# A change to a kernel

A Trainium2 kernel in raw Bass. Each change is traced through the code before it is run; then its result is given, and at the end why.

## The inputs

From the reference program:

~~~python
D_MODEL = 1024
BATCH = 1
SEQ = 256
DEPTH = 4
CTX_LEN = 256
GRID_W = 64
N_MIXERS = 4
QBLOCK = 128
ROPE_THETA = 10000.0
NORM_EPS = 1e-6
LN_EPS = 1e-5
N_MOD = 6
A_HEADS = 16
A_KV_HEADS = 4
A_HEAD_DIM = 64
B_HEADS = 8
B_HEAD_DIM = 64
C_HEADS = 4
C_KEY_DIM = D_MODEL // 2
C_VAL_DIM = D_MODEL
C_GATE_RANK = 16
C_GATE_NORMALIZER = 16.0
C_CHUNK = 64
D_HEADS = 16
D_HEAD_DIM = 64
WIN_R = 8
WIN_C = 16
FF_DIM = 2816
CONV_W = 3
DEEPNORM_ALPHA = (2 * DEPTH) ** 0.25
DEEPNORM_BETA = (8 * DEPTH) ** -0.25
kernel_name = "hybrid_diffusion_interleaved_block"
~~~

The reference program's inputs, by name, type and shape:

~~~text
x: float32 [1, 256, 1024]
c: float32 [1, 1024]
ctx: float32 [1, 256, 1024]
c_ctx: float32 [1024]
mod_w: float32 [4, 1024, 6144]
mod_b: float32 [4, 6144]
ln1_g: float32 [4, 1024]
ln1_b: float32 [4, 1024]
ffn_w_up: float32 [4, 1024, 5632]
ffn_conv_w: float32 [4, 3, 5632]
ffn_conv_b: float32 [4, 5632]
ffn_w_down: float32 [4, 2816, 1024]
ln2_g: float32 [4, 1024]
ln2_b: float32 [4, 1024]
a_w_qkv: float32 [1, 1024, 1536]
a_q_norm: float32 [1, 64]
a_k_norm: float32 [1, 64]
a_w_o: float32 [1, 1024, 1024]
b_w_qkv: float32 [1, 1024, 3072]
b_lambda_q1: float32 [1, 64]
b_lambda_k1: float32 [1, 64]
b_lambda_q2: float32 [1, 64]
b_lambda_k2: float32 [1, 64]
b_subln: float32 [1, 128]
b_w_o: float32 [1, 1024, 1024]
c_w_in: float32 [1, 1024, 3104]
c_w_gate_fwd: float32 [1, 16, 512]
c_b_gate_fwd: float32 [1, 512]
c_w_gate_bwd: float32 [1, 16, 512]
c_b_gate_bwd: float32 [1, 512]
c_norm: float32 [1, 256]
c_w_o: float32 [1, 1024, 1024]
d_w_qkv: float32 [1, 1024, 3072]
d_rpb: float32 [1, 16, 15, 31]
d_w_o: float32 [1, 1024, 1024]
~~~

## The kernel

This version passes the check below. Parts that the changes do not touch are left out, as marked.

~~~python
import functools
import math
from collections import namedtuple
from contextlib import ExitStack
import numpy as np
import concourse.bass as bass
import concourse.mybir as mybir
f32, f32r = mybir.dt.float32, mybir.dt.float32r
ACT, ALU = mybir.ActivationFunctionType, mybir.AluOpType
AX = mybir.AxisListType.X
P = 128
D, DEPTH = 1024, 4
CTX, LAT = 256, 256
T = CTX + LAT
DT = D // P
FF = 2816
FT = FF // P
GRID_W = 64
# ... lines 19 to 27 left out
R_LAYER = 256
# ... lines 29 to 35 stand in the diff
MAPS, TURN = 5, 3
SLAB = 1024
NB = 512
# ... lines 39 to 45 left out
def constants():
# ... lines 47 to 58 left out
    pair = i % 32
# ... lines 60 to 67 stand in the diff
    window = np.tile(np.where(col_in, 0.0, -1e30).astype(np.float32)[::-1], (2, 1))
# ... lines 69 to 72 left out
class Count:
    def __init__(self, sem):
        self.sem, self.n = sem, 0
    def up(self, ins, by=1):
# ... lines 77 to 86 stand in the diff
    return [m for m in range(48) if 4 + m * (2 * FT - 4) // 48 == 2 * j + k] if i + 1 < layers else []
def qkv_tiles(i):
    return list(range(8, 16)) + list(range(8)) if i == 3 else list(range(16))
Event = namedtuple("Event", "dt cols part last")
def halves(st):
    return [slice(CTX, T)] if st // 2 == DEPTH - 1 else [slice(0, CTX), slice(CTX, T)]
def make_events(st):
    if len(halves(st)) == 1:
        return [Event(dt, halves(st)[0], None, dt == DT - 1) for dt in range(DT)]
    whole = 4 if st % 2 == 0 else 7
# ... lines 97 to 163 stand in the diff
        def place(name, shape, dt=f32, at=None):
            size = int(np.prod(shape[1:])) * mybir.dt.size(dt)
            offset = top[0] if at is None else at[0]
            (top if at is None else at)[0] += (size + 63) // 64 * 64
            return nc.alloc_sbuf_tensor_at(name, list(shape), dt, offset=offset)
        xn = place("xn", [P, DT, T])
        h_hi, h_lo = place("h_hi", [P, DT, T], f32r), place("h_lo", [P, DT, T], f32r)
        raw = [place(f"slab_raw{s}", [P, SLAB]) for s in range(SLOTS)]
        whi = [place(f"slab_hi{s}", [P, SLAB], f32r) for s in range(SLOTS)]
        wlo = [place(f"slab_lo{s}", [P, SLAB], f32r) for s in range(SLOTS)]
        swap_at, rotary_at = [top[0] + 4 * K_SWAP], [top[0] + 4 * K_COS]
        cst = place("cst", [P, K_N])
# ... lines 176 to 178 left out
        prm = place("prm", [P, DEPTH * R_LAYER])
        k_endT, scores = place("k_endT", [P, CH], at=prm_at), place("scores", [P, CH], at=prm_at)
        modT = [place(f"modT{s}", [P, N_MOD * DT, 2]) for s in range(2)]
# ... lines 182 to 192 stand in the diff
        res_t = [place(f"res_t{s}", [P, T], at=work) for s in range(2)]
# ... lines 194 to 204 left out
        at = [arena]
# ... lines 206 to 208 left out
        at = [arena]
        g_hi, g_lo = place("g_hi", [P, FT, T], f32r, at=at), place("g_lo", [P, FT, T], f32r, at=at)
        hb = [place(f"hb{s}", [P, 2, CTX], at=at) for s in range(2)]
        at = [arena]
# ... lines 213 to 218 left out
        at = [own]
# ... lines 220 to 223 left out
        at = [own]
# ... lines 225 to 227 left out
        at = [own]
        bias = place("bias", [P, D_HEADS, 6 * GRID_W], at=at)
        window = place("window", [P, GRID_W], at=at)
        at = [arena + 4 * (16 * T + 4 * D)]
# ... lines 232 to 247 left out
        at = [arena]
# ... lines 249 to 251 left out
        bank = [nc.alloc_psum_tensor(f"bank{b}", [P, NB], f32) for b in range(8)]
        LN_SUM, LN_SQ, MOD_ACC, MOD_T = bank[4], bank[5], bank[6], bank[7]
        def sem(name):
            return ctx.enter_context(nc.semaphore(name))
        loaded = [sem(f"slab_loaded{s}") for s in range(SLOTS)]
        s_hi, s_lo, s_used = sem("slab_hi_ready"), sem("slab_lo_ready"), sem("slab_used")
# ... lines 258 to 265 stand in the diff
            "residual_added", "sum_added", "squared", "squares_added", "stats_full",
            "mean_ready", "var_ready", "rstd_ready", "centred", "xn_ready"))
        s_cond_z, s_x1 = sem("cond_cleared"), sem("latents_modulated")
        s_x0, s_part, s_res = sem("input_turned"), sem("context_projected"), sem("context_residual_scaled")
        s_hf = sem("h_modulated")
        s_hhi, s_hlo = sem("h_hi_ready"), sem("h_lo_ready")
        s_tap1, s_tap2, s_silu, s_gmul, s_ghi, s_glo = (sem(n) for n in (
            "conv_centre_tap", "conv_left_tap", "silu_done", "gated", "g_hi_ready", "g_lo_ready"))
        s_dve, s_act = sem("dve_step"), sem("act_step")
        s_kd, s_window = sem("keys_doubled"), sem("bias_masked")
        s_lam_p, s_lam_d, s_lam_e, s_gains = (sem(n) for n in (
            "lambda_products", "lambda_dots", "lambda_exps", "gains_ready"))
        s_outf, s_outt, s_outv, s_out = sem("out_scaled"), sem("out_transposed"), sem("out_copied"), sem("out_stored")
        att = {}
        for i in (0, 1, 3):
            att[i] = {n: sem(f"{n}_{i}") for n in (
                "qk_ready", "swapped", "score_full", "biased", "context_copied", "negmax", "exped", "p_ready", "p_turned",
                "pt_ready", "pv_full", "o_hi", "o_lo")}
            if i < 2:
                att[i].update({n: sem(f"{n}_{i}") for n in ("squared_h", "ss_full", "rs_ready", "o_normed")})
        att[2] = {n: sem(f"gla_{n}") for n in (
# ... lines 287 to 289 left out
        block = ctx.enter_context(nc.Block())
# ... lines 291 to 297 stand in the diff
            return [s for s in ((0, slice(0, CTX)), (1, slice(CTX, T))) if s[1].start < c.stop and c.start < s[1].stop]
        events = [make_events(st) for st in range(2 * layers)]
        def slab_range(st, e):
            i, ev = st // 2, events[st][e]
            if st % 2 == 0:
                return at_slab["wo", i][ev.dt], at_slab["wo", i][ev.dt] + 1
            return at_slab["down", i][ev.dt], at_slab["down", i][ev.dt] + 3
# ... lines 305 to 324 left out
        def gain(st):
# ... lines 326 to 329 left out
            return prm[:, r:r + DT], prm[:, r + DT:r + 2 * DT]
        def mod(st, which):
# ... lines 332 to 340 stand in the diff
            if kind == "v":
                _, name, c, q = s
                return a[name][0, 4 * q * P:(4 * q + 4) * P, c:c + 256].rearrange("(k p) c -> p k c", p=P), 4
            if kind == "up":
                _, i, c = s
# ... lines 346 to 353 stand in the diff
            n = (A_HEADS, B_HEADS, 0, D_HEADS)[i]
# ... lines 355 to 372 left out
        def half(ap, l, right_half):
# ... lines 374 to 376 left out
        def _(sp):
# ... lines 378 to 399 stand in the diff
                    if table < 12:
                        par, r = table // 6, table % 6
                        sp.dma_start(bias[64 * par:64 * par + 64, :, GRID_W * r:GRID_W * r + GRID_W],
# ... lines 403 to 410 stand in the diff
        @block.scalar
        def _(act):
            step = Count(s_act)
            act.dma_start(small_row[:], a["small"]).then_inc(s_small, 16)
            rounded = [0]
            def split(n):
                if n >= n_slabs:
# ... lines 418 to 429 stand in the diff
            def modulate(st, p, pr):
# ... lines 431 to 465 left out
            def scaled(st, fg, e):
# ... lines 467 to 480 left out
                ins.then_inc(s_res if ev.part == 0 else s_free["act"], 1)
            def residual(st, fg):
# ... lines 483 to 485 left out
                whole = sum(x.part is None for x in ev)
                for e in range(whole):
                    splits_to(slab_range(st, e)[1] - 1 + AHEAD)
# ... lines 489 to 496 stand in the diff
                    return
                end = slab_range(st, len(ev) - 1)[1]
                for e in range(whole, DT):
                    splits_to(min(slab_range(st, e)[1] - 1 + AHEAD, end - 1))
# ... lines 501 to 538 left out
            def qkv_norm_rope(n, fg):
# ... lines 540 to 545 left out
                for ft in range(10):
# ... lines 547 to 549 left out
                    act.wait_ge(s_used, n)
                    if ft >= 2:
                        act.wait_ge(S["ss_full"], ft - 1)
# ... lines 553 to 561 stand in the diff
                    n += 1
# ... lines 563 to 569 left out
            def qkv_plain(i, n, fg):
                S = att[i]
                for ft in range(16):
# ... lines 573 to 576 left out
                    dst = qk[:, tile, :]
# ... lines 578 to 585 left out
            def attention(i):
                S, U = att[i], attention_units(i)
# ... lines 588 to 598 left out
                for u in range(len(U) + TURN + 7):
# ... lines 600 to 614 left out
                    if 0 <= u - TURN < len(U):
# ... lines 616 to 622 left out
                        slot, block = (w // 2 % 2, w % 2) if i == 1 else (2 * (w // 4 % 2) + w % 2, w // 2 % 2)
# ... lines 624 to 626 left out
                    if i == 1:
                        for stage, lag in enumerate((TURN + 3, TURN + 5, TURN + 6)):
# ... lines 629 to 638 left out
                            else:
# ... lines 640 to 646 stand in the diff
                        act.wait_ge(S["pv_full"], pv_count(w + 1))
                        if i == 0:
                            nc.scalar.activation(h_hi[:, o, :], bank[6 + o % 2][:], ACT.Copy).then_inc(S["o_hi"], 1)
                        else:
                            nc.scalar.activation(h_hi[:, o, c].rearrange("p (r c) -> p r c", c=GRID_W),
                                                 mirrored(bank[6 + o % 2][:, c]), ACT.Copy).then_inc(S["o_hi"], 1)
# ... lines 653 to 738 left out
            def gla():
# ... lines 740 to 762 left out
                for w in range(C_ITEMS):
# ... lines 764 to 775 left out
                    if w % 4 == 3:
# ... lines 777 to 805 stand in the diff
                if i == 0:
# ... lines 807 to 821 left out
                def round_product(j):
                    act.wait_ge(s_gmul, FT * i + 1 + j)
                    nc.scalar.activation(g_hi[:, j, c], g32[j % 2][:, c], ACT.Copy).then_inc(s_ghi, 1)
                for j in range(FT):
# ... lines 826 to 832 stand in the diff
                            conv[k][u][:, c], bank[(fg + 2 * j + k) % 4][:, c], ACT.Identity,
# ... lines 834 to 841 stand in the diff
                        round_product(j - 1)
                round_product(FT - 1)
                residual(st + 1, start["down", i][1])
            for k in range(DT):
                act.wait_ge(s_xn, n_steps(2 * layers, 0, k // 2) + 1)
# ... lines 847 to 850 left out
        def _(dve):
# ... lines 852 to 855 left out
            rounded = [0]
            def split(n):
                if n >= n_slabs:
# ... lines 859 to 877 stand in the diff
                to = modT[i % 2][:].rearrange("p (g b) s -> p g b s", b=4)
                bias_b = prm[:, R_LAYER * i:R_LAYER * i + N_MOD * DT].rearrange("p (g b) -> p g b", b=4)
                for s in range(2):
                    ins = nc.vector.tensor_tensor(to[:, g0:g1, :, s], of[:, g0:g1, :, s], bias_b[:, g0:g1, :], ALU.add)
# ... lines 882 to 922 left out
            def add(st, fg, e):
                ev = events[st][e]
                if ev.part == 0:
                    dve.wait_ge(s_res, context_events_before(st, e) + 1)
                else:
                    dve.wait_ge(s_free["act"], freed[fg + ev.dt][1])
                nc.vector.scalar_tensor_tensor(xn[:, ev.dt, ev.cols], xn[:, ev.dt, ev.cols],
                                               coef[st % 2][:, 4, ev.dt:ev.dt + 1], res_t[e % 2][:, ev.cols],
                                               ALU.mult, ALU.add).then_inc(s_y, 1)
            def add_square(st, e):
# ... lines 933 to 938 left out
                nc.vector.tensor_tensor(acc_q[:, ev.cols], acc_q[:, ev.cols], sq[e % 2][:, ev.cols],
                                        ALU.add).then_inc(s_qsum, 1)
            def residual(st, fg):
# ... lines 942 to 945 left out
                for e in range(whole):
                    splits_to(slab_range(st, e)[1] - 1 + AHEAD)
                    add(st, fg, e)
                    if e:
                        add_square(st, e - 1)
                    if e == 1 and st % 2 and i + 1 < layers:
# ... lines 952 to 963 stand in the diff
                end = slab_range(st, len(ev) - 1)[1]
                for e in range(whole, DT):
                    splits_to(min(slab_range(st, e)[1] - 1 + AHEAD, end - 1))
                    add(st, fg, e)
# ... lines 968 to 1017 left out
            def rope(S, ft, ps, tmp):
# ... lines 1019 to 1023 left out
                nc.vector.tensor_tensor(qk[:, ft, CTX:T], qk[:, ft, CTX:T], tmp[:], ALU.add).then_inc(S["qk_ready"], 1)
            def qkv_norm_rope(n, fg):
# ... lines 1026 to 1031 left out
                for ft in range(10):
                    if ft:
                        split(n + AHEAD)
                    n += 1
                    if ft >= 1:
# ... lines 1037 to 1046 stand in the diff
                v_out(n, fg + 10, 1)
# ... lines 1048 to 1061 left out
            def attention(i):
                S, U = att[i], attention_units(i)
# ... lines 1064 to 1076 left out
                for u in range(len(U) + TURN + 7):
# ... lines 1078 to 1093 left out
                    if 0 <= w < len(U):
# ... lines 1095 to 1103 left out
                        else:
# ... lines 1105 to 1107 left out
                            nc.vector.scalar_tensor_tensor(p1[w % MAPS][:, 0:nk], p2[w % MAPS][:, 0:nk],
                                                           stat[:, 5, w:w + 1], p1[w % MAPS][:, 0:nk],
                                                           ALU.mult, ALU.add).then_inc(S["p_ready"], 1)
                    w = u - TURN - 5
                    if i == 1 and 0 <= w < len(U) and w % per_o == per_o - 1:
                        o = w // per_o
                        dve.wait_ge(S["rs_ready"], o + 1)
                        if o:
# ... lines 1116 to 1122 stand in the diff
                        dve.wait_ge(S["o_hi"], o + 1)
                        lo, source, hi = h_lo[:, o, c], (o32 if i == 1 else bank[6 + o % 2])[:, c], h_hi[:, o, c].bitcast(f32)
                        if i == 3:
                            rows_of = "p (r c) -> p r c"
                            lo, source, hi = lo.rearrange(rows_of, c=GRID_W), mirrored(source), hi.rearrange(rows_of, c=GRID_W)
                        nc.vector.tensor_tensor(lo, source, hi, ALU.subtract).then_inc(S["o_lo"], 1)
# ... lines 1129 to 1257 left out
                head_lo(C_HEADS - 1)
# ... lines 1259 to 1289 stand in the diff
            dve.wait_ge(s_x0, DT)
            for pr in range(PAIRS):
                if pr:
                    dve.wait_ge(s_hlo, h_steps(0, 1, pr - 1) + 1)
                for k in range(2 * pr, 2 * pr + 2):
# ... lines 1295 to 1303 stand in the diff
                if i == 0:
# ... lines 1305 to 1314 left out
                def round_rest(j):
                    dve.wait_ge(s_ghi, FT * i + 1 + j)
                    nc.vector.tensor_tensor(g_lo[:, j, c], g32[j % 2][:, c], g_hi[:, j, c].bitcast(f32),
                                            ALU.subtract).then_inc(s_glo, 1)
                for j in range(FT):
# ... lines 1320 to 1326 stand in the diff
                        ps = bank[(fg + group) % 4][:, c].rearrange(runs, t=LAT)
                        dst = conv[k][u][:, c].rearrange(runs, t=LAT)
                        nc.vector.scalar_tensor_tensor(dst[:, :, 1:LAT], ps[:, :, 0:LAT - 1], prm[:, w:w + 1],
                                                       dst[:, :, 1:LAT], ALU.mult, ALU.add).then_inc(s_tap2, 1)
                        dve.wait_ge(s_tap2, 2 * FT * i + group + 1)
# ... lines 1332 to 1345 stand in the diff
            for q in range(4):
                dve.wait_ge(s_outt, q + 1)
                nc.vector.tensor_copy(out_tok[:, q // 2, NB * (q % 2):NB * (q % 2) + NB], bank[q][:]).then_inc(s_outv, 1)
        @block.gpsimd
        def _(pool):
            def add(st, e):
                ev = events[st][e]
                pool.wait_ge(s_y, events_before(st, e) + 1)
                if e == 0:
                    nc.gpsimd.tensor_copy(acc_s[:, ev.cols], xn[:, 0, ev.cols]).then_inc(s_sum, 1)
                else:
                    pool.wait_ge(s_sum, sums_before(st, e))
                    nc.gpsimd.tensor_tensor(acc_s[:, ev.cols], acc_s[:, ev.cols], xn[:, ev.dt, ev.cols],
                                            ALU.add).then_inc(s_sum, 1)
# ... lines 1360 to 1452 left out
        def _(pe):
# ... lines 1454 to 1459 left out
            def split_ready(n):
                pe.wait_ge(s_hi, n + 1)
                pe.wait_ge(s_lo, n + 1)
# ... lines 1463 to 1495 left out
            def group_free(fg):
# ... lines 1497 to 1513 stand in the diff
                    pe.wait_ge(s_mod_in, part)
                for b in range(4):
                    ins = mm(MOD_T[:, 2 * GROUPS * b:2 * GROUPS * (b + 1)], mod_row[:, b * P:(b + 1) * P], sel,
# ... lines 1517 to 1550 left out
            def qkv_norm_rope(n, fg):
# ... lines 1552 to 1562 left out
                for ft in range(10):
                    if ft == 0:
                        split_ready(n + 1)
                        for k in range(DT):
                            if k % 2 == 0:
                                pe.wait_ge(s_hlo, h_steps(0, 1, k // 2) + 1)
                            for j in range(2):
                                slot, wc = (n + j) % SLOTS, slice(k * P, (k + 1) * P)
                                ins = three(bank[(fg + j) % 4][:], whi[slot][:, wc], wlo[slot][:, wc], h_hi[:, k, :],
                                            h_lo[:, k, :], k == 0, k == DT - 1)
                                if k == DT - 1:
                                    ins.then_inc(s_used, 1)
                    elif ft >= 2:
                        group_free(fg + ft)
                        project(n, bank[(fg + ft) % 4], h_hi, h_lo, slice(0, T), done=s_used)
                    n += 1
                    if ft:
                        squares(ft - 1)
# ... lines 1581 to 1588 stand in the diff
            def qkv_plain(i, n, fg):
# ... lines 1590 to 1599 left out
            def turn(S, ft, fg):
                pe.wait_ge(s_free["act"], freed[fg + ft][1])
# ... lines 1602 to 1604 left out
            def attention(i):
                S, U = att[i], attention_units(i)
# ... lines 1607 to 1635 left out
                for u in range(-1, len(U) + TURN + 4):
# ... lines 1637 to 1640 left out
                    if 0 <= w < len(U):
# ... lines 1642 to 1647 left out
                            ins = nc.tensor.transpose(pb[:, kt * P:kt * P + P], p1[w % MAPS][:, kt * P:kt * P + P], ident)
# ... lines 1649 to 1655 stand in the diff
                        o = w // per_o
# ... lines 1657 to 1664 left out
                    if i != 1 and 0 <= w < len(U) and w % 4 == 2:
                        quad = w // 4
                        hd, s, _ = U[4 * quad]
# ... lines 1668 to 1791 left out
            pe.wait_ge(s_cond, 32)
# ... lines 1793 to 1802 stand in the diff
                    pe.wait_ge(s_rows, 16)
                    for b in range(2):
                        for r in range(4):
                            ins = nc.tensor.transpose(bank[2 + b][:, r * P:r * P + P], rows[:, 4 * b + r, :], ident)
                        ins.then_inc(s_rows_t, 1)
                if g in (1, 2):
                    pe.wait_ge(s_tok, 32)
                    for k in range(4 * g - 4, 4 * g):
                        if k >= 2:
                            pe.wait_ge(s_x0, k - 1)
# ... lines 1813 to 1816 left out
            for i in range(layers):
# ... lines 1818 to 1828 left out
                def out_project(e, done):
                    ev = events[st][e]
                    first = att[i]["o_lo"]
                    project(at_slab["wo", i][ev.dt], bank[(fg + ev.dt) % 4], h_hi, h_lo, ev.cols, done=done,
                            ready=(lambda k: (first, k + 1)) if e == 0 else None)
                whole = sum(ev.part is None for ev in events[st])
# ... lines 1835 to 1844 stand in the diff
                        out_project(e, s_part)
# ... lines 1846 to 1861 left out
                for j in range(FT):
                    for k in range(2):
                        n = at_slab["up", i][2 * j + k]
                        if j >= (2 if whole < DT else 1):
# ... lines 1866 to 1873 stand in the diff
                    project(at_slab["down", i][dt] + q, bank[(fg + dt) % 4], g_hi, g_lo, cc, k0, nk, q == 0, q == 2,
# ... lines 1875 to 1912 left out
    table = _np.concatenate(per_layer, 0)
# ... lines 1914 to 1935 left out
~~~

## The check

Each version is built for the chip and then run in the instruction-level simulator with its race detector on. The run must end, and the outputs must be finite and agree with the reference within bounds. A version can fail by a data race, a semaphore race, a deadlock, NaN or inf, wrong values, a read of memory that it has not written, or a refusal by the build. The simulator fills memory that was never written with NaN and refuses most reads of bytes that still belong to an earlier tile.

## Change 1, to the kernel above

~~~diff
--- before.py
+++ after.py
@@ -29,7 +29,7 @@
 K_ID, K_ONES, K_SWAP, K_HEAD, K_COS, K_SIN, K_EPS, K_MEAN, K_SEL = 0, 128, 256, 384, 512, 768, 1024, 1032, 1160
 K_N = 1184
 GROUPS = 12
-MOD_ROWS = 4 * GROUPS
+TILE = 32
 SLOTS = 4
 AHEAD = SLOTS - 1
 PAIRS = DT // 2
@@ -60,8 +60,9 @@
     k[:, K_COS:K_COS + LAT] = np.cos(ang).T[pair]
     k[:, K_SIN:K_SIN + LAT] = np.sin(ang).T[pair] * np.where(i % HD < 32, -1.0, 1.0)[:, None]
     k[:, K_EPS], k[:, K_EPS + 1], k[:, K_EPS + 2] = NORM_EPS, LN_EPS, 1.0
-    for r in range(MOD_ROWS):
-        k[r, K_SEL + r // 2] = 1.0
+    for j in range(P // TILE):
+        for r in range(2 * GROUPS):
+            k[TILE * j + r, K_SEL + r] = 1.0
     cq = np.arange(GRID_W)
     c0 = np.clip(cq - WIN_C // 2, 0, GRID_W - WIN_C)
     col_in = (cq[None, :] >= c0[:, None]) & (cq[None, :] < c0[:, None] + WIN_C)
@@ -77,10 +78,15 @@
         ins.then_inc(self.sem, by)
         self.n += by
         return self.n
+def mod_groups(part):
+    return ((0, 0, 4), (0, 4, 9), (0, 9, 12))[part] if part < 3 else (part - 2, 0, GROUPS)
+def mod_items(part):
+    i, g0, g1 = mod_groups(part)
+    return [(i, g, h, q) for h in range(2) for g in range(g0, g1) for q in range(2)]
 def mods_after(phase, tile):
     if phase == "qkv":
         return (range(0), range(0, 4))[tile] if tile < 2 else range(2 * tile, 2 * tile + 2)
-    return range(20 + 3 * tile, 23 + 3 * tile) if tile < 4 else range(0)
+    return range(3 * tile, 3 * tile + 3) if tile < 4 else range(0)
 def mod_events(i, part):
     return part + 1 if i == 0 else i + 3
 def mods_in_up(i, j, k, layers):
@@ -97,67 +103,79 @@
     return [Event(dt, slice(0, T), None, False) for dt in range(whole)] + [
         Event(dt, c, part, dt == DT - 1) for part, c in enumerate(halves(st)) for dt in range(whole, DT)]
 def make_plan(layers):
-    slabs, owner, start, at = [], [], {}, {}
-    def mod_group(layer, g):
-        slabs.extend(("mod", layer, g, q) for q in range(4))
-    start["mod"] = (0, 0)
-    for g in range(4):
-        mod_group(0, g)
+    slabs, owner, mods, order, start, at = [], [], [], [], {}, {}
+    def add(slab):
+        order.append(("dense", len(slabs)))
+        slabs.append(slab)
+    def add_mods(part, which):
+        for m in which:
+            order.append(("mod", len(mods)))
+            mods.append(mod_items(part)[m])
+    add_mods(0, range(16))
     for i in range(layers):
         start["qkv", i] = (len(slabs), len(owner))
         if i == 0:
             for ft in range(10):
-                slabs.append(("f", "a_w_qkv", ft * P, 0, 8))
+                add(("f", "a_w_qkv", ft * P, 0, 8))
                 owner.append("dve")
-                slabs.extend(("mod", 0, 4 + m // 4, m % 4) for m in mods_after("qkv", ft))
-            slabs.extend(("v", "a_w_qkv", 1280, q) for q in range(2))
+                add_mods(1, mods_after("qkv", ft))
+            for q in range(2):
+                add(("v", "a_w_qkv", 1280, q))
             owner += ["dve"] * 2
         elif i == 1 or i == 3:
             name = "b_w_qkv" if i == 1 else "d_w_qkv"
             for ft in qkv_tiles(i):
-                slabs.append(("f", name, ft * P, 0, 8))
+                add(("f", name, ft * P, 0, 8))
                 owner.append("act")
             for g in range(4):
-                slabs.extend(("v", name, 2048 + 256 * g, q) for q in range(2))
+                for q in range(2):
+                    add(("v", name, 2048 + 256 * g, q))
                 owner += ["dve"] * 2
         else:
             for ft in range(16):
-                slabs.append(("f", "c_w_in", (2048 + ft * P) if ft < 8 else (ft - 8) * P, 0, 8))
+                add(("f", "c_w_in", (2048 + ft * P) if ft < 8 else (ft - 8) * P, 0, 8))
                 owner.append("act")
             for g in range(4):
-                slabs.extend(("v", "c_w_in", 1024 + 256 * g, q) for q in range(2))
+                for q in range(2):
+                    add(("v", "c_w_in", 1024 + 256 * g, q))
                 owner += ["dve"] * 2
         start["wo", i] = (len(slabs), len(owner))
         at["wo", i] = []
         for dt in range(DT):
             at["wo", i].append(len(slabs))
-            slabs.append(("f", "abcd"[i] + "_w_o", dt * P, 0, 8))
+            add(("f", "abcd"[i] + "_w_o", dt * P, 0, 8))
             owner.append("act")
             if i == 0:
-                slabs.extend(("mod", 0, 4 + m // 4, m % 4) for m in mods_after("wo", dt))
+                add_mods(2, mods_after("wo", dt))
         start["up", i] = (len(slabs), len(owner))
         at["up", i] = []
         for j in range(FT):
             for k in range(2):
                 at["up", i].append(len(slabs))
-                slabs.append(("up", i, FF * k + j * P))
+                add(("up", i, FF * k + j * P))
                 owner.append("dve")
-                slabs.extend(("mod", i + 1, m // 4, m % 4) for m in mods_in_up(i, j, k, layers))
+                add_mods(i + 3, mods_in_up(i, j, k, layers))
         start["down", i] = (len(slabs), len(owner))
         at["down", i] = []
         for dt in range(DT):
             at["down", i].append(len(slabs))
             for k0, nk in ((0, 8), (8, 8), (16, 6)):
-                slabs.append(("down", i, dt * P, k0, nk))
+                add(("down", i, dt * P, k0, nk))
             owner.append("act")
     freed, seen = [], {"act": 0, "dve": 0}
     for e in owner:
         seen[e] += 1
         freed.append((e, seen[e]))
-    return slabs, freed, start, at
+    return slabs, freed, mods, order, start, at
 def build_program(nc, a, layers=DEPTH, probe=None):
-    slabs, freed, start, at_slab = make_plan(layers)
+    slabs, freed, mods, order, start, at_slab = make_plan(layers)
     n_slabs = len(slabs)
+    place_of = {entry: place for place, entry in enumerate(order)}
+    def raw_slot(kind, n):
+        place = place_of[kind, n]
+        return place % SLOTS, 16 * (place // SLOTS + 1)
+    def mods_before(part):
+        return sum(len(mod_items(p)) for p in range(part))
     ctx = ExitStack()
     with ctx:
         top = [(nc.sbuf_base + 63) // 64 * 64]
@@ -182,11 +200,11 @@
         coef = [place(f"coef{s}", [P, 6, DT]) for s in range(2)]
         unit_gb = place("unit_gb", [P, 2, DT])
         mod_row_at = [top[0]]
-        mod_row = place("mod_row", [MOD_ROWS, NB])
+        mod_row = place("mod_row", [P, NB])
         w_gate = place("w_gate", [48, C_KEY], at=mod_row_at)
-        cond = place("cond", [P, 2, DT])
-        cond_wide = place("cond_wide", [P, DT * MOD_ROWS + MOD_ROWS - 4], f32r)
-        cond4 = cond_wide[:, MOD_ROWS - 4:].rearrange("p (k c) -> p k c", c=MOD_ROWS)
+        cond_pad = 2 * (GROUPS - 1)
+        cond_wide = place("cond_wide", [P, cond_pad + TILE * DT])
+        cond = cond_wide[:, cond_pad:].rearrange("p (k c) -> p k c", c=TILE)
         small = place("small", [P, 32])
         mean, rstd = place("mean", [P, T]), place("rstd", [P, T])
         work = [top[0]]
@@ -258,8 +276,9 @@
         s_free = {"act": sem("group_freed_act"), "dve": sem("group_freed_dve")}
         s_cst, s_cond, s_tok, s_rows, s_small, s_bias_in = (sem(n) for n in (
             "consts_in", "cond_in", "tokens_in", "rows_in", "small_in", "bias_in"))
-        s_cond_t, s_cond_a, s_cond_v, s_rows_t, s_rows_v, s_tok_t = (sem(n) for n in (
-            "cond_transposed", "cond_act", "cond_split", "rows_transposed", "rows_copied", "tokens_transposed"))
+        s_cond_t, s_cond_a, s_rows_t, s_rows_v, s_tok_t = (sem(n) for n in (
+            "cond_transposed", "cond_act", "rows_transposed", "rows_copied", "tokens_transposed"))
+        s_mod_used = sem("mod_slab_used")
         s_mod_row, s_mod_t, s_mod_in, s_coef = (sem(n) for n in (
             "mod_row_copied", "mod_transposed", "mod_evacuated", "coefficients_ready"))
         s_y, s_sum, s_sqd, s_qsum, s_stats, s_mean, s_var, s_rstd, s_cen, s_xn = (sem(n) for n in (
@@ -291,7 +310,7 @@
         ident, swap, ones, heads, average = (cst[:, c:c + P] for c in (K_ID, K_SWAP, K_ONES, K_HEAD, K_MEAN))
         cos, sin = cst[:, K_COS:K_COS + LAT], cst[:, K_SIN:K_SIN + LAT]
         eps_norm, eps_ln, one = (cst[:, K_EPS + c:K_EPS + c + 1] for c in range(3))
-        sel = cst[0:MOD_ROWS, K_SEL:K_SEL + 2 * GROUPS]
+        sel = cst[:, K_SEL:K_SEL + 2 * GROUPS]
         def cols(i, part):
             return slice(CTX, T) if i == DEPTH - 1 and part == "tail" else slice(0, T)
         def segs(c):
@@ -332,9 +351,6 @@
             return (3 * (st % 2) + which) * DT
         def src(s):
             kind = s[0]
-            if kind == "mod":
-                _, i, g, q = s
-                return a["mod_w"][i, 2 * q * P:(2 * q + 2) * P, g * NB:(g + 1) * NB].rearrange("(k p) c -> p k c", p=P), 2
             if kind == "f":
                 _, name, c, k0, nk = s
                 return a[name][0, k0 * P:(k0 + nk) * P, c:c + P].rearrange("(k p) c -> p k c", p=P), nk
@@ -346,8 +362,12 @@
                 return a["ffn_w_up"][i, :, c:c + P].rearrange("(k p) c -> p k c", p=P), 8
             _, i, c, k0, nk = s
             return a["ffn_w_down"][i, k0 * P:(k0 + nk) * P, c:c + P].rearrange("(k p) c -> p k c", p=P), nk
+        def mod_source(m):
+            i, g, h, q = mods[m]
+            c = NB * g + NB // 2 * h
+            return a["mod_w"][i, 4 * q * P:4 * (q + 1) * P, c:c + NB // 2].rearrange("(k p) c -> p k c", p=P)
         def width(s):
-            return {"mod": SLAB, "v": SLAB, "up": SLAB}.get(s[0]) or s[4] * P
+            return {"v": SLAB, "up": SLAB}.get(s[0]) or s[4] * P
         def mirrored(ap):
             return ap.rearrange("p (r c) -> p r c", c=GRID_W)[:, :, ::-1]
         def attention_units(i):
@@ -378,22 +398,31 @@
             sp.dma_start(cst[:], a["k_const"]).then_inc(s_cst, 16)
             sp.dma_start(cond_row[0:DT, :], a["c_ctx"].rearrange("(k p) -> k p", p=P)).then_inc(s_cond, 16)
             sp.dma_start(cond_row[DT:2 * DT, :], a["c"][0].rearrange("(k p) -> k p", p=P)).then_inc(s_cond, 16)
-            def load(n):
-                source, nk = src(slabs[n])
-                if n >= SLOTS:
-                    sp.wait_ge(s_hi, n - SLOTS + 1)
-                    sp.wait_ge(s_lo, n - SLOTS + 1)
-                dst = raw[n % SLOTS][:, 0:width(slabs[n])].rearrange("p (k c) -> p k c", k=nk)
-                sp.dma_start(dst, source).then_inc(loaded[n % SLOTS], 16)
-            n = 0
-            while n < n_slabs:
-                if n == 4:
+            def load(place):
+                kind, n = order[place]
+                if place >= SLOTS:
+                    before, m = order[place - SLOTS]
+                    if before == "mod":
+                        sp.wait_ge(s_mod_used, m + 1)
+                    else:
+                        sp.wait_ge(s_hi, m + 1)
+                        sp.wait_ge(s_lo, m + 1)
+                if kind == "mod":
+                    source, nk, w = mod_source(n), 4, SLAB
+                else:
+                    (source, nk), w = src(slabs[n]), width(slabs[n])
+                slot, _ = raw_slot(kind, n)
+                dst = raw[slot][:, 0:w].rearrange("p (k c) -> p k c", k=nk)
+                sp.dma_start(dst, source).then_inc(loaded[slot], 16)
+            for place in range(len(order)):
+                if place == 4:
                     sp.dma_start(rows[:], a["rows"].rearrange("(r p) d -> p r d", p=P)).then_inc(s_rows, 16)
-                if n == 6:
+                if place == 6:
                     sp.dma_start(tok[:, 0:2, :], a["ctx"][0].rearrange("(t p) d -> p t d", p=P)).then_inc(s_tok, 16)
-                if n == 8:
+                if place == 8:
                     sp.dma_start(tok[:, 2:4, :], a["x"][0].rearrange("(t p) d -> p t d", p=P)).then_inc(s_tok, 16)
-                table = n - start["qkv", 3][0] - 6
+                kind, n = order[place]
+                table = n - start["qkv", 3][0] - 6 if kind == "dense" else -1
                 if 0 <= table <= 12:
                     if table == 0:
                         sp.wait_ge(s_hlo, h_steps(6, 1, PAIRS - 1) + 1)
@@ -403,8 +432,7 @@
                                      rpb_block((5, 4)[par] + r)).then_inc(s_bias_in, 16)
                     else:
                         sp.dma_start(window[:], a["k_window"]).then_inc(s_bias_in, 16)
-                load(n)
-                n += 1
+                load(place)
             sp.wait_ge(s_outv, 4)
             sp.dma_start(a["out"][0].rearrange("(t p) d -> p t d", p=P), out_tok[:]).then_inc(s_out, 16)
             sp.wait_ge(s_out, 16)
@@ -418,12 +446,12 @@
                     return
                 assert n == rounded[0]
                 rounded[0] = n + 1
-                slot = n % SLOTS
-                act.wait_ge(loaded[slot], 16 * (n // SLOTS + 1))
+                slot, (of, filled) = n % SLOTS, raw_slot("dense", n)
+                act.wait_ge(loaded[of], filled)
                 if n >= SLOTS:
                     act.wait_ge(s_used, n - SLOTS + 1)
                 w = width(slabs[n])
-                nc.scalar.activation(whi[slot][:, 0:w], raw[slot][:, 0:w], ACT.Copy).then_inc(s_hi, 1)
+                nc.scalar.activation(whi[slot][:, 0:w], raw[of][:, 0:w], ACT.Copy).then_inc(s_hi, 1)
             def splits_to(n):
                 while rounded[0] <= min(n, n_slabs - 1):
                     split(rounded[0])
@@ -489,8 +517,6 @@
                     if e:
                         square(st, e - 1)
                     scaled(st, fg, e)
-                    for m in mods_after("wo", e) if st == 0 else ():
-                        splits_to(rounded[0])
                 if len(halves(st)) == 1:
                     square(st, whole - 1)
                     normaliser(st, 0)
@@ -553,9 +579,6 @@
                     nc.scalar.activation(sqa[ft % 2][:], bank[(fg + ft) % 4][:], ACT.Square).then_inc(S["squared_h"], 1)
                     if ft:
                         roots(ft - 1)
-                    for m in mods_after("qkv", ft):
-                        split(n + AHEAD)
-                        n += 1
                 roots(9)
                 for q in range(2):
                     split(n + AHEAD)
@@ -640,7 +663,7 @@
                                 act.wait_ge(S["o_normed"], o + 1)
                                 nc.scalar.activation(h_hi[:, o, :], o32[:], ACT.Copy).then_inc(S["o_hi"], 1)
                         continue
-                    w = u - TURN - 3
+                    w = u - TURN - 4
                     if 0 <= w < len(U) and w % per_o == per_o - 1:
                         o = w // per_o
                         c = slice(CTX, T) if i == 3 else slice(0, T)
@@ -777,29 +800,23 @@
                         head_squares(w // 4)
                 head_root(C_HEADS - 1)
                 head_hi(C_HEADS - 1)
-            for n in range(AHEAD):
-                split(n)
             act.wait_ge(s_cond_z, 1)
             act.wait_ge(s_cond_t, 1)
-            nc.scalar.activation(cond[:].rearrange("p s k -> p (s k)"), bank[4][:, 0:16], ACT.Silu).then_inc(s_cond_a, 1)
-            act.wait_ge(s_cond_a, 1)
             for s in range(2):
-                ins = nc.scalar.activation(cond4[:, :, 2 * s], cond[:, s, :], ACT.Copy)
+                ins = nc.scalar.activation(cond[:, :, s], bank[4][:, DT * s:DT * s + DT], ACT.Silu)
             ins.then_inc(s_cond_a, 1)
-            for n in range(16):
-                split(n + AHEAD)
-                if n in (6, 7, 10, 11):
-                    for k in range(4 * (n // 4 - 1) + 2 * (n % 2), 4 * (n // 4 - 1) + 2 * (n % 2) + 2):
-                        act.wait_ge(s_tok_t, k + 1)
-                        nc.scalar.activation(xn[:, k, :], bank[k % 2][:], ACT.Copy).then_inc(s_x0, 1)
+            for k in range(DT):
+                act.wait_ge(s_tok_t, k + 1)
+                nc.scalar.activation(xn[:, k, :], bank[k % 2][:], ACT.Copy).then_inc(s_x0, 1)
             act.wait_ge(s_lam_d, 1)
             nc.scalar.activation(small[:, 11:13], bank[5][:, 0:2], ACT.Exp).then_inc(s_lam_e, 1)
             nc.scalar.preload_act_table_set("natural_log_exp_and_others")
             act.wait_ge(s_x0, DT)
+            splits_to(1)
             for pr in range(PAIRS):
                 for p in range(2):
                     modulate(0, p, pr)
-            splits_to(start["qkv", 0][0] + AHEAD)
+            splits_to(AHEAD)
             for i in range(layers):
                 st = 2 * i
                 n, fg = start["qkv", i]
@@ -826,7 +843,7 @@
                     u = j % 2
                     for k in range(2):
                         n = at_slab["up", i][2 * j + k]
-                        splits_to(n + AHEAD)
+                        splits_to(n + AHEAD - 1)
                         act.wait_ge(s_used, n + 1)
                         tile = FT * k + j
                         nc.scalar.activation(
@@ -834,8 +851,7 @@
                             bias=prm[:, R_LAYER * i + R_CB + tile:R_LAYER * i + R_CB + tile + 1],
                             scale=prm[:, R_LAYER * i + R_CW + 2 * FT + tile:R_LAYER * i + R_CW + 2 * FT + tile + 1]
                             ).then_inc(s_tap1, 1)
-                        for m in mods_in_up(i, j, k, layers):
-                            splits_to(rounded[0])
+                        splits_to(n + AHEAD)
                     act.wait_ge(s_free["dve"], freed[fg + 2 * j][1])
                     nc.scalar.activation(conv[0][u][:, c], conv[0][u][:, c], ACT.Silu).then_inc(s_silu, 1)
                     if j:
@@ -859,19 +875,19 @@
                     return
                 assert n == rounded[0]
                 rounded[0] = n + 1
-                slot = n % SLOTS
+                slot, (of, _) = n % SLOTS, raw_slot("dense", n)
                 dve.wait_ge(s_hi, n + 1)
                 w = width(slabs[n])
-                nc.vector.tensor_tensor(wlo[slot][:, 0:w], raw[slot][:, 0:w], whi[slot][:, 0:w].bitcast(f32),
+                nc.vector.tensor_tensor(wlo[slot][:, 0:w], raw[of][:, 0:w], whi[slot][:, 0:w].bitcast(f32),
                                         ALU.subtract).then_inc(s_lo, 1)
             def splits_to(n):
                 while rounded[0] <= min(n, n_slabs - 1):
                     split(rounded[0])
-            def mod_row_copy(part, n):
-                dve.wait_ge(s_used, n + 1)
+            def mod_row_copy(part):
+                dve.wait_ge(s_mod_used, mods_before(part + 1))
                 if part:
                     dve.wait_ge(s_mod_t, part)
-                nc.vector.tensor_copy(mod_row[:], MOD_ACC[0:MOD_ROWS, :]).then_inc(s_mod_row, 1)
+                nc.vector.tensor_copy(mod_row[:], MOD_ACC[:]).then_inc(s_mod_row, 1)
             def mod_evacuate(i, g0, g1, part):
                 dve.wait_ge(s_mod_t, part + 1)
                 of = MOD_T[:, 0:N_MOD * DT * 2].rearrange("p (b g s) -> p g b s", b=4, s=2)
@@ -952,12 +968,8 @@
                         mod_evacuate(i + 1, 0, GROUPS, i + 3)
                     if e == 2 and st % 2 and i + 1 < layers:
                         coefficients(st + 1, mod_events(i + 1, 0))
-                    n = slab_range(st, e)[1]
-                    for m in mods_after("wo", e) if st == 0 else ():
-                        splits_to(rounded[0])
-                        n += 1
                     if st == 0 and e == 3:
-                        mod_row_copy(2, n - 1)
+                        mod_row_copy(2)
                 if len(halves(st)) == 1:
                     variance(st, 0)
                     return
@@ -1037,10 +1049,7 @@
                         norm(ft - 1)
                     if ft >= 2:
                         rope(S, ft - 2, bank[5][:, 0:LAT], rope_t)
-                    for m in mods_after("qkv", ft):
-                        split(n + AHEAD)
-                        n += 1
-                mod_row_copy(1, n - 1)
+                mod_row_copy(1)
                 norm(9)
                 rope(S, 8, bank[5][:, 0:LAT], rope_t)
                 rope(S, 9, bank[5][:, 0:LAT], rope_t)
@@ -1116,7 +1125,7 @@
                             dve.wait_ge(S["o_lo"], o)
                         nc.vector.scalar_tensor_tensor(o32[:], bank[6 + o % 2][:], small[:, 15:16], rsb[:],
                                                        ALU.mult, ALU.mult).then_inc(S["o_normed"], 1)
-                    w = u - TURN - (6 if i == 1 else 3)
+                    w = u - TURN - (6 if i == 1 else 4)
                     if 0 <= w < len(U) and w % per_o == per_o - 1:
                         o = w // per_o
                         c = slice(CTX, T) if i == 3 else slice(0, T)
@@ -1259,31 +1268,20 @@
             nc.vector.memset(cond_wide[:].bitcast(f32), 0.0).then_inc(s_cond_z, 1)
             nc.vector.memset(unit_gb[:, 0, :], 1.0)
             link(nc.vector.memset(unit_gb[:, 1, :], 0.0))
-            for n in range(AHEAD):
-                split(n)
-            dve.wait_ge(s_cond_a, 2)
-            for s in range(2):
-                ins = nc.vector.tensor_tensor(cond4[:, :, 2 * s + 1], cond[:, s, :],
-                                              cond4[:, :, 2 * s].bitcast(f32), ALU.subtract)
-            ins.then_inc(s_cond_v, 1)
             dve.wait_ge(s_cond_t, 2)
             link(nc.vector.tensor_copy(small[:], bank[5][:, 0:32]))
             nc.vector.tensor_tensor(small[0:HD, 9:10], small[0:HD, 5:6], small[0:HD, 6:7], ALU.mult)
             nc.vector.tensor_tensor(small[0:HD, 10:11], small[0:HD, 7:8], small[0:HD, 8:9], ALU.mult).then_inc(s_lam_p, 1)
             nc.vector.tensor_scalar(small[:, 14:15], small[:, 0:1], SCALE, None, ALU.mult)
             link(nc.vector.tensor_scalar(small[:, 15:16], small[:, 2:3], 1.0 - LAM_INIT, None, ALU.mult))
-            for g in range(4):
-                for q in range(4):
-                    split(4 * g + q + AHEAD)
-                if g == 0:
-                    for b in range(2):
-                        dve.wait_ge(s_rows_t, b + 1)
-                        nc.vector.tensor_copy(prm[:, NB * b:NB * b + NB], bank[2 + b][:]).then_inc(s_rows_v, 1)
+            for b in range(2):
+                dve.wait_ge(s_rows_t, b + 1)
+                nc.vector.tensor_copy(prm[:, NB * b:NB * b + NB], bank[2 + b][:]).then_inc(s_rows_v, 1)
             dve.wait_ge(s_rows_v, 2)
             dve.wait_ge(s_lam_e, 1)
             link(nc.vector.tensor_tensor(small[:, 13:14], small[:, 12:13], small[:, 11:12], ALU.subtract))
             link(nc.vector.tensor_scalar(small[:, 13:14], small[:, 13:14], LAM_INIT, None, ALU.subtract))
-            mod_row_copy(0, 15)
+            mod_row_copy(0)
             mod_evacuate(0, 0, 4, 0)
             coefficients(0, mod_events(0, 0))
             dve.wait_ge(s_coef, 1)
@@ -1295,9 +1293,13 @@
                     ins = nc.vector.tensor_scalar(hb[1][:, k % 2, :], xn[:, k, CTX:T], coef[0][:, 1, k:k + 1],
                                                   coef[0][:, 3, k:k + 1], ALU.mult, ALU.add)
                 ins.then_inc(s_x1, 1)
+                if pr == 0:
+                    split(0)
                 for p in range(2):
                     rest(0, p, pr)
-            splits_to(start["qkv", 0][0] + AHEAD)
+                if pr == 0:
+                    split(1)
+            splits_to(AHEAD)
             for i in range(layers):
                 st = 2 * i
                 n, fg = start["qkv", i]
@@ -1320,7 +1322,7 @@
                     u = j % 2
                     for k in range(2):
                         group = 2 * j + k
-                        splits_to(at_slab["up", i][group] + AHEAD)
+                        splits_to(at_slab["up", i][group] + AHEAD - 1)
                         dve.wait_ge(s_tap1, 2 * FT * i + group + 1)
                         w = R_LAYER * i + R_CW + FT * k + j
                         runs = "p (s t) -> p s t"
@@ -1332,14 +1334,13 @@
                         nc.vector.scalar_tensor_tensor(dst[:, :, 0:LAT - 1], ps[:, :, 1:LAT],
                                                        prm[:, 4 * FT + w:4 * FT + w + 1],
                                                        dst[:, :, 0:LAT - 1], ALU.mult, ALU.add).then_inc(s_free["dve"], 1)
-                        for m in mods_in_up(i, j, k, layers):
-                            splits_to(rounded[0])
+                        splits_to(at_slab["up", i][group] + AHEAD)
                     if j:
                         round_rest(j - 1)
                 splits_to(at_slab["down", i][0] - 1 + AHEAD)
                 round_rest(FT - 1)
                 if i + 1 < layers:
-                    mod_row_copy(i + 3, at_slab["down", i][0] - 1)
+                    mod_row_copy(i + 3)
                 residual(st + 1, start["down", i][1])
             for pr in range(PAIRS):
                 scale_xn(2 * layers, 0, pr)
@@ -1497,17 +1498,20 @@
                 if fg >= 4:
                     who, count = freed[fg - 4]
                     pe.wait_ge(s_free[who], count)
-            def mod_slab(n, part, m, first, last):
-                split_ready(n)
-                if first and part:
+            def mod_slab(part, m):
+                n = mods_before(part) + m
+                slot, filled = raw_slot("mod", n)
+                pe.wait_ge(loaded[slot], filled)
+                if m == 0 and part:
                     pe.wait_ge(s_mod_row, part)
-                slot, g, q = n % SLOTS, m // 4, m % 4
-                for k in range(2):
-                    z = MOD_ROWS * (2 * q + k + 1) - 4 * (g + 1)
-                    for half, w in enumerate((whi, wlo)):
-                        ins = mm(MOD_ACC[0:MOD_ROWS, :], cond_wide[:, z:z + MOD_ROWS], w[slot][:, NB * k:NB * k + NB],
-                                 start=first and k == 0 and half == 0, stop=last and k == 1 and half == 1)
-                ins.then_inc(s_used, 1)
+                _, g0, g1 = mod_groups(part)
+                _, g, h, q = mods[n]
+                for j in range(P // TILE):
+                    z = cond_pad - 2 * g + TILE * (4 * q + j)
+                    ins = mm(MOD_ACC[TILE * j:TILE * j + TILE, NB // 2 * h:NB // 2 * h + NB // 2], cond_wide[:, z:z + TILE],
+                             raw[slot][:, NB // 2 * j:NB // 2 * j + NB // 2], start=g == g0 and q == 0,
+                             stop=g == g1 - 1 and q == 1)
+                ins.then_inc(s_mod_used, 1)
             def mod_turn(part):
                 pe.wait_ge(s_mod_row, part + 1)
                 if part:
@@ -1581,8 +1585,7 @@
                     if ft >= 2:
                         turn(ft - 2)
                     for m in mods_after("qkv", ft):
-                        mod_slab(n, 1, 16 + m, m == 0, m == 19)
-                        n += 1
+                        mod_slab(1, m)
                 squares(9)
                 v_project(n, fg + 10, 1, between={1: lambda: turn(8), 3: lambda: turn(9)})
                 mod_turn(1)
@@ -1649,7 +1652,7 @@
                         ins.then_inc(S["p_turned"], 1)
                     if maps == 2:
                         score(u + 1)
-                    w = u - TURN - 2
+                    w = u - TURN - (2 if i == 1 else 3)
                     if i == 1 and 0 <= w < len(U) and w % 2 == 0:
                         p = w // 2
                         hd, s, _ = U[w]
@@ -1793,10 +1796,10 @@
             nc.tensor.transpose(bank[4][:, 0:16], cond_row[:], ident[0:16, 0:16]).then_inc(s_cond_t, 1)
             pe.wait_ge(s_small, 16)
             nc.tensor.transpose(bank[5][:, 0:32], small_row[:], ident[0:32, 0:32]).then_inc(s_cond_t, 1)
-            pe.wait_ge(s_cond_v, 1)
+            pe.wait_ge(s_cond_a, 1)
             for g in range(4):
                 for q in range(4):
-                    mod_slab(4 * g + q, 0, 4 * g + q, g == q == 0, g == q == 3)
+                    mod_slab(0, 4 * g + q)
                 if g == 0:
                     pe.wait_ge(s_lam_p, 1)
                     mm(bank[5][:, 0:2], ones[0:HD, :], small[0:HD, 9:11], start=True, stop=True).then_inc(s_lam_d, 1)
@@ -1835,10 +1838,8 @@
                 for e in range(whole):
                     group_free(fg + e)
                     out_project(e, s_used)
-                    n = at_slab["wo", i][e] + 1
                     for m in mods_after("wo", e) if i == 0 else ():
-                        mod_slab(n, 2, 16 + m, m == 20, m == 31)
-                        n += 1
+                        mod_slab(2, m)
                 if whole < DT:
                     for e in range(whole, DT):
                         group_free(fg + e)
@@ -1866,8 +1867,7 @@
                             group_free(fg + 2 * j + k)
                             project(n, bank[(fg + 2 * j + k) % 4], h_hi, h_lo, c, done=s_used)
                         for m in mods_in_up(i, j, k, layers):
-                            n += 1
-                            mod_slab(n, i + 3, m, m == 0, m == 47)
+                            mod_slab(i + 3, m)
                 fg = start["down", i][1]
                 def down_project(dt, q, cc, done=None):
                     k0, nk = ((0, 8), (8, 8), (16, 6))[q]
~~~

### Trace

1. Hunks in order.
 - Constants: `MOD_ROWS` goes, `TILE = 32` comes; `K_SEL` gets ones at rows 32j+r.
 - Helpers: `mod_groups`, `mod_items`; `mods_after("wo", ...)` is renumbered.
 - `make_plan`: dense slabs and mod slabs are numbered apart; `order` gives load places.
 - `build_program`: `raw_slot` maps a place to a raw slot and a `loaded` count.
 - Buffers: `mod_row` becomes [128, 512], `cond_wide` f32 [128, 278], `sel` 128 rows.
 - Semaphores: `s_cond_v` goes, `s_mod_used` comes.
 - SP: `load(place)` waits on the entry four places earlier.
 - ACT and DVE `split`: raw slot by place, `whi`/`wlo` slot by dense n; mod splits are removed.
 - Attention: the o and PV lags grow by one for layers other than 1.
 - Prologues of ACT and DVE: `splits_to(1)` or `split(0)`, `split(1)`, then `splits_to(AHEAD)`.
 - Up phase: `AHEAD - 1` first, then `AHEAD`.
 - PE: `mod_slab` reads `raw` directly into four 32-partition tiles of `MOD_ACC`.

2. Counts of mod items. Part 0 has 2·4·2 = 16, part 1 has 2·5·2 = 20, part 2 has 12, later parts 48. `mods_after("qkv", t)` gives none, 0..3, then pairs 4..19, so 20. `mods_after("wo", t)` gives 0..11. All agree.

3. Does the stationary window pick the right row? `cond_pad` = 22 and `z = cond_pad - 2 * g + TILE * (4 * q + j)`. Conditioning columns of chunk k sit at 22+32k and the next one, so they land on rows 2g and 2g+1. For g = 11, k = 0, z = 0; for g = 0, k = 7, the end is 246+32 = 278, the tensor's width. The window reaches from −2g to 31−2g around its chunk, so neighbouring chunks at ±32 stay outside. The remaining columns are the memset zeros, ordered by `s_cond_z` before ACT's Silu, and `s_cond_a` before PE.

4. Does `start` damage the other column half? The Trainium skill's PSUM page says a first matmul clears bits over the whole bank × quadrant. Items run h outermost, so half 0 has finished when half 1 starts in the same quadrant; clearing leaves its data intact. The four j tiles are different quadrants. Quadrant j holds chunks j and 4+j, and `sel` over 128 rows adds the four quadrants in `mod_turn`. All 32 rows of each quadrant are written, so `mod_row` takes no stale row. The arithmetic holds.

5. Attention lags. For i = 3, PV of quad q moves to u = 4q+5+TURN, and o_hi/o_lo to 4q+7+TURN; both move by one. The last PV, at w = len−2, comes at u = len+TURN+1, inside PE's range ending at len+TURN+3. ACT's last o is at u = len+TURN+3, inside len+TURN+6. The pT copy for quad q+2 begins at 4q+8+TURN, after the PV. This closes.

6. Places in `order`. Part 0 fills places 0..15. Then dense 0 is place 16, and tile 0 adds no mods. Dense 1 is place 17. Tile 1 adds `range(0, 4)`: mod entries 16..19 at places 18..21. Dense 2 is place 22, mods 20 and 21 are 23 and 24, dense 3 is place 25.

7. Can the loads for dense 0 and 1 proceed? Place 16 waits for entry 12 and place 17 for entry 13: `s_mod_used` ≥ 13 and 14. PE's part 0 reaches 16 without needing a split. Places 18 and 19 wait for 15 and 16, also reached. Places 20 and 21 wait for the splits of dense 0 and dense 1, which ACT's `splits_to(1)` and DVE's two splits supply. So loads up to place 21 are issued.

8. Place 22. `order[18]` is ("mod", 16), so SP runs `sp.wait_ge(s_mod_used, m + 1)` with value 17. Part 0 gives 16. The seventeenth increment is PE's `mod_slab(1, 0)`, issued by `for m in mods_after("qkv", ft)` at ft = 1.

9. What must PE pass before that? At ft = 0 it projects tiles 0 and 1 for all k; that needs `split_ready(n + 1)`, dense 1, and the four h pairs, all available. At ft = 1 the `elif ft >= 2` branch is skipped, then `if ft: squares(ft - 1)` runs `squares(0)`, and only after it the mod loop. The body of `squares` is left out. What is printed shows its operand: ACT writes `sqa[ft % 2]` with `.then_inc(S["squared_h"], 1)`, and `act.wait_ge(S["ss_full"], ft - 1)` guards reuse of that buffer two tiles later. Thus `squares(0)` consumes the Square of tile 0 and has to await it.

10. When does ACT issue that Square? It stands in `qkv_norm_rope`, within `for i in range(layers)`. Before the loop stands `splits_to(AHEAD)`, that is dense 2 and 3. For dense 2, `raw_slot` gives slot 22 % 4 = 2 and count 16·(5+1) = 96, so `act.wait_ge(loaded[of], filled)` needs the load of place 22.

11. Does another path break the circle? ACT has `rounded` = 2 there, so the while loop really calls `split(2)`; it is not skipped. DVE's `splits_to(AHEAD)` waits on `s_hi` ≥ 3 and supplies nothing either. SP issues loads in one sequence and is stopped at place 22. No other printed line increments `s_mod_used`. The circle is: ACT awaits load 22, SP awaits mod 16 consumed, PE awaits tile 0's Square, ACT's Square lies behind the wait. Under the old numbering, ACT's split to place 19 rounded mods 0 and 1 itself, so slots were freed without PE.

12. Remaining place: the up phase. Splitting only to `n + AHEAD - 1` before the tap leaves the last dense slab until after it, which loosens the same kind of dependence; the qkv prologue did not receive that treatment. Nothing there is met earlier.

13. Forecast: the values computed by the new mod path look right, and the ranges agree. The fault met first is the circular wait at place 22, certain on every schedule since all its counts are fixed. An unprinted line it rests on is the wait within `squares`; its operand makes that wait necessary, and without it, at a guess, the failure would be a race instead. A hang is expected in layer 0's first projection.

Verdict before the run: it deadlocks (chance of passing: 4 in 100).

### Result

The version deadlocked.

~~~text
DeadlockException: Deadlock detected!
simulate(): machine quiescent with 26 timeline(s) still parked — deadlock:
  core 0 I-10973: parked on SemWait { wait: SyncWait { sync_type: semaphore, id: 125, ant_name: Some("residual_added"), wait_mode: sem_ge_imm, wait_value: Some(1), wait_reg: None }, receive_overhead_ns: 35 }
  core 0 I-12397: parked on SemWait { wait: SyncWait { sync_type: semaphore, id: 174, ant_name: Some("squared_h_0"), wait_mode: sem_ge_imm, wait_value: Some(1), wait_reg: None }, receive_overhead_ns: 29 }
  core 0 I-1791: parked on SemWait { wait: SyncWait { sync_type: semaphore, id: 102, ant_name: Some("slab_loaded2"), wait_mode: sem_ge_imm, wait_value: Some(96), wait_reg: None }, receive_overhead_ns: 8 }
  core 0 I-213: parked on SemWait { wait: SyncWait { sync_type: semaphore, id: 120, ant_name: Some("mod_slab_used"), wait_mode: sem_ge_imm, wait_value: Some(17), wait_reg: None }, receive_overhead_ns: 0 }
  core 0 I-6480: parked on SemWait { wait: SyncWait { sync_type: semaphore, id: 104, ant_name: Some("slab_hi_ready"), wait_mode: sem_ge_imm, wait_value: Some(3), wait_reg: None }, receive_overhead_ns: 7 }
[cut]
~~~

## Trying a fix

Steps 8 to 11 found it: `slab_loaded2` 96, `mod_slab_used` 17, `squared_h_0` 1, `slab_hi_ready` 3; the list is cut. The same slip in `wo`: dense 14, likely split before attention, needs mods 36 to 38 consumed. `order` must place tile mods `AHEAD` dense slabs later, covering left-out splits.

~~~diff
--- before.py
+++ after.py
@@ -104,8 +104,9 @@
         Event(dt, c, part, dt == DT - 1) for part, c in enumerate(halves(st)) for dt in range(whole, DT)]
 def make_plan(layers):
-    slabs, owner, mods, order, start, at = [], [], [], [], {}, {}
+    slabs, owner, mods, order, start, at, late = [], [], [], [], {}, {}, {}
     def add(slab):
         order.append(("dense", len(slabs)))
         slabs.append(slab)
+        add_mods(*late.pop(len(slabs) - 1, (0, ())))
     def add_mods(part, which):
         for m in which:
@@ -119,5 +120,5 @@
                 add(("f", "a_w_qkv", ft * P, 0, 8))
                 owner.append("dve")
-                add_mods(1, mods_after("qkv", ft))
+                late[len(slabs) - 1 + AHEAD] = (1, mods_after("qkv", ft))
             for q in range(2):
                 add(("v", "a_w_qkv", 1280, q))
@@ -147,5 +148,5 @@
             owner.append("act")
             if i == 0:
-                add_mods(2, mods_after("wo", dt))
+                late[len(slabs) - 1 + AHEAD] = (2, mods_after("wo", dt))
         start["up", i] = (len(slabs), len(owner))
         at["up", i] = []
~~~

Dense 0 to 3 take places 16 to 19 and wait only for mods 12 to 15. Mods 16 to 19 follow dense 4 and need its split, which precedes the second Square. Dense 14 precedes every `wo` mod. Mod numbering keeps its order, and the up phase already has enough distance. The risk is a left-out split with a different lookahead, or a numerical or race fault that the hang hid. Chance of passing: 81 in 100.

The patched version passed the check.

The run confirms that the hang is gone, but not on a chip, where it was not run. The patch cures the circle and keeps the direct reading of `raw`. It loads each tile's mods three dense slabs later in the queue than change 1 did. The cause's "must place tile mods `AHEAD` dense slabs later" is too strict: by the printed counts, and with the left-out splits at a lookahead of `AHEAD`, two slabs would break both circles. Of "Mods 16 to 19 follow dense 4 and need its split", the need holds for mod 19 alone. The `wo` hazard rests partly on left-out lines; no run tested it alone.

## Why change 1 failed

A load queue issued in order stops at its first unmet wait, so no load that a consumer depends on may stand behind a wait for that consumer. The rule follows from SP's loop over `order`. In the original kernel a load waited on `s_hi` and `s_lo`, and `splits_to(start["qkv", 0][0] + AHEAD)` rounded mod slabs too, so a raw slot did not await its own slab's matmul. A chip would hang too: the Trainium skill's page on debugging hangs names unsatisfiable semaphore waits as a cause.

The trace in hindsight. The forecast was right, and steps 8 to 11 decided it. One side remark in step 11 is false: "slots were freed without PE". In the original, `split(19)` still ran `act.wait_ge(s_used, n - SLOTS + 1)`, value 16, so PE had to finish a slab four earlier, though not the mod itself. Step 9 inferred the wait inside the left-out `squares`; the `squared_h_0` park bears it out. Step 13's "the failure would be a race instead" was a guess about a case that does not arise, and a wrong one: PE would read `sqa[0]` before ACT wrote it, a read of memory that was never written. The trace stopped at place 22 and did not follow the `wo` mods, whose places carry the same slip if dense 14 is split before attention. Step 5 rested partly on left-out lines, such as the value of `per_o`; the patched version passed with those attention lags unchanged.

To carry over. When a buffer's release moves from an early copy to its final consumer, follow the in-order load queue: every load needed before that consumer can run must precede the load that waits for the consumer.
